# A change to a kernel

A Trainium2 kernel in raw Bass. Each change is traced through the code before it is run; then its result is given, and at the end why.

## The inputs

From the reference program:

~~~python
D_MODEL = 1024
BATCH = 1
SEQ = 1024
DEPTH = 1
DEC_BATCH = 8
DEC_SEQ = 4
PAST_LEN = 2048
PAGE_SIZE = 128
N_HEADS = 8
HEAD_DIM = 64
ATT_WIDTH = N_HEADS * HEAD_DIM
CONV_GROUPS = 8
CONV_GROUP_CH = 64
CONV_CH = CONV_GROUPS * CONV_GROUP_CH
CONV_WIDTH = 3
D_FF = 4 * D_MODEL
Q_BLOCK = 128
EPS = 1e-6
N_MOD = 6
SB_SCALE = 1.0 / math.sqrt(HEAD_DIM)
SB_BIAS_INIT = -8.0
IN_SPLITS = (ATT_WIDTH,) * 3 + (CONV_CH,) * 3 + (D_MODEL,) * 2
IN_WIDTH = sum(IN_SPLITS)
IN_OFFSETS = np.cumsum(IN_SPLITS)[:-1].tolist()
kernel_name = "stickbreak_shortconv_gated_hybrid_step"
_drawn_inputs = setup_inputs
def setup_inputs(seed: int = 0) -> dict:
    key = jax.random.key(seed)
    ks = jax.random.split(key, 24)
    n_pages = PAST_LEN // PAGE_SIZE
    n_used = DEC_BATCH * n_pages
    n_phys = n_used + max(1, n_used // 4)
    f32 = jnp.float32
    nrm = lambda k, s, scale: jax.random.normal(k, s, f32) * scale
    page_table = jax.random.permutation(ks[7], n_phys)[:n_used].reshape(DEC_BATCH, n_pages).astype(jnp.int32)
    return {
        "x_prompt": nrm(ks[0], (BATCH, SEQ, D_MODEL), 1.0),
        "x_sample": nrm(ks[1], (DEC_BATCH, DEC_SEQ, D_MODEL), 1.0),
        "c_prompt": nrm(ks[2], (BATCH, D_MODEL), 1.0),
        "c_sample": nrm(ks[3], (DEC_BATCH, D_MODEL), 1.0),
        "cache_k": nrm(ks[4], (DEPTH, n_phys, PAGE_SIZE, N_HEADS, HEAD_DIM), 1.0),
        "cache_v": nrm(ks[5], (DEPTH, n_phys, PAGE_SIZE, N_HEADS, HEAD_DIM), 1.0),
        "state_conv": nrm(ks[6], (DEPTH, DEC_BATCH, CONV_WIDTH - 1, CONV_CH), 1.0),
        "page_table": page_table,
        "rms_g1": 1.0 + nrm(ks[8], (DEPTH, D_MODEL), 0.02),
        "rms_g2": 1.0 + nrm(ks[9], (DEPTH, D_MODEL), 0.02),
        "w_ada": nrm(ks[10], (DEPTH, D_MODEL, N_MOD * D_MODEL), 0.2 * D_MODEL ** -0.5),
        "b_ada": nrm(ks[11], (DEPTH, N_MOD * D_MODEL), 0.01),
        "w_in": nrm(ks[12], (DEPTH, D_MODEL, IN_WIDTH), D_MODEL ** -0.5),
        "q_norm_g": 1.0 + nrm(ks[13], (DEPTH, HEAD_DIM), 0.02),
        "k_norm_g": 1.0 + nrm(ks[14], (DEPTH, HEAD_DIM), 0.02),
        "sb_bias": SB_BIAS_INIT + nrm(ks[22], (DEPTH, N_HEADS), 0.1),
        "conv_w": nrm(ks[15], (DEPTH, CONV_WIDTH, CONV_CH), CONV_WIDTH ** -0.5),
        "conv_b": nrm(ks[16], (DEPTH, CONV_CH), 0.01),
        "w_att_out": nrm(ks[17], (DEPTH, ATT_WIDTH, D_MODEL), ATT_WIDTH ** -0.5),
        "w_conv_out": nrm(ks[18], (DEPTH, CONV_CH, D_MODEL), CONV_CH ** -0.5),
        "w_o": nrm(ks[19], (DEPTH, D_MODEL, D_MODEL), D_MODEL ** -0.5),
        "w_mlp1": nrm(ks[20], (DEPTH, D_MODEL, D_FF), D_MODEL ** -0.5),
        "w_mlp2": nrm(ks[21], (DEPTH, D_FF, D_MODEL), D_FF ** -0.5),
    }
def setup_inputs(seed=0):
    import zlib
    import numpy as np
    out = dict(_drawn_inputs(seed))
    spreads = {}
    factors = {'cache_k': 8.0,
     'cache_v': 8.0,
     'rms_g2': 8.0,
     'b_ada': 2.856,
     'q_norm_g': 8.0,
     'k_norm_g': 2.93,
     'sb_bias': 8.0,
     'conv_b': 64.0,
     'w_att_out': 8.0,
     'state_conv': 5.905}
    for name, (base, spread) in spreads.items():
        noise = np.random.default_rng([zlib.crc32(name.encode()), seed]).standard_normal(out[name].shape)
        drawn = base * np.exp(spread * noise) if base else spread * noise
        out[name] = __import__('jax').numpy.asarray(drawn.astype(out[name].dtype))
    for name, factor in factors.items():
        out[name] = (out[name] * factor).astype(out[name].dtype)
    return out
~~~

## The kernel

This version passes the check below. Parts that the changes do not touch are left out, as marked.

~~~python
from contextlib import ExitStack
from collections import namedtuple
import numpy as np
import concourse.bass as bass
from concourse import mybir
F32 = mybir.dt.float32
F32R = mybir.dt.float32r
I32 = mybir.dt.int32
ALU = mybir.AluOpType
ACT = mybir.ActivationFunctionType
ds = bass.ds
P = 128
# ... lines 13 to 55 left out
Group = namedtuple("Group", "kind u c bank eng at before")
# ... lines 57 to 123 left out
        both = banks if kind == "s" else (banks[(n - self.base) % len(banks)],)
        before = sorted({self.held[x] for x in both if x in self.held})
# ... lines 126 to 186 left out
        before = u - 6 if u in (12, 13) else 0 if u == 4 else u - 2
# ... lines 188 to 198 left out
    return PLAN.mlp0 + max(i + 1 for i, x in enumerate(HALVES) if x.u == u)
def tiles_before(p):
    return 6 * min(p, PLAIN) + 4 * max(p - PLAIN, 0)
Tile = namedtuple("Tile", "n block half at")
TILES = {1: Tile(0, 0, 0, 1), 4: Tile(1, 1, 1, 2), 5: Tile(2, 0, 1, 1), 6: Tile(3, 1, 0, 0)}
T_AT = {GROUP_OF["m1", 0, 0, 0] + 3 + n: n for n in range(6)}
T_AT.update({GROUP_OF["m2", 0, d, 2]: n for d, n in ((1, 6), (3, 7), (5, 8), (6, 9), (7, 10))})
T_AT[GROUP_OF["s", PLAIN, 1]] = 11
T_HIGH = {GROUP_OF["m1", 1, 1, 1]: 0, GROUP_OF["m1", 1, 1, 2]: 2, GROUP_OF["m2", 0, 0, 2]: 1, GROUP_OF["m2", 0, 6, 2]: 3}
T_NTH = {0: 1, 2: 2, 1: 3, 3: 4}
Step = namedtuple("Step", "p i c n final")
STEPS = []
for _p in range(NPAIR):
    for _i in range(8):
        for _c in range((8 - _i + 3) // 4):
            _n = min(512, SEQ - P * _i - 512 * _c)
            STEPS.append(Step(_p, _i, _c, _n, P * _i + 512 * _c + _n == SEQ))
NSTEP = len(STEPS)
ITEMS = [(g, j) for g in (0, 1) for j in range(-1, PAGES)]
NITEM = len(ITEMS)
TICKS = 51
MIX0 = PLAN.phase["mix"][0]
DENSE_A, DENSE_B, ITEM_AT, TURN_AT, ADA_AT, ADA_TURN_AT = {}, {}, {}, {}, {}, {}
def ticks():
    g, m, n = MIX0, 0, 16
    end = PLAN.phase["merge"][0]
    for k in range(TICKS):
        if g < end:
            DENSE_A[k] = g
            g += 1
        if g < end and (k % 8 in (0, 1, 3, 4, 6) or k >= NSTEP):
            DENSE_B[k] = g
            g += 1
        if k % 4 != 3 and m < NITEM:
            ITEM_AT[k] = m
            m += 1
        if k in ITEM_AT and m > 1:
            TURN_AT[k] = m - 2
        elif m == NITEM and m - 1 not in TURN_AT.values():
            TURN_AT[k] = m - 1
        if k % 3 != 0 and n < 48:
            ADA_AT[k] = n
            ADA_TURN_AT[k + 1] = n
            n += 1
# ... lines 243 to 249 stand in the diff
for _k in range(TICKS):
    if _k in DENSE_A:
        PLACE_OF_GROUP[DENSE_A[_k]] = place(_k, "dense_a")
    if _k in DENSE_B:
        PLACE_OF_GROUP[DENSE_B[_k]] = place(_k, "dense_b")
def raw_order():
    out = [("dense", u) for u in range(14)]
    middle = [(PLACE_OF_GROUP[PLAN.free_at(u) - 1], "dense", u) for u in range(14, 40)]
    middle += [(place(k, "ada"), "ada", m) for k, m in ADA_AT.items()]
    late = [("dense", u) for u in range(40, len(PLAN.where))]
    return out + [(a, b) for _, a, b in sorted(middle)] + late
RAW = raw_order()
RAW_OF = {x: i for i, x in enumerate(RAW)}
NRAW = 3
ADA_FIRST = [m for b in range(DB) for m in (b, DB + b)]
ADA_ORDER = ADA_FIRST + [m for kind, m in RAW if kind == "ada"]
ADA_NTH = {m: i for i, m in enumerate(ADA_ORDER)}
def kv_order():
    out = []
    for k in range(TICKS):
        if k in ITEM_AT and ITEMS[ITEM_AT[k]][1] >= 0:
            out.append(("k", ITEM_AT[k], place(k, "sscore")))
        if k in TURN_AT and ITEMS[TURN_AT[k]][1] >= 0:
            out.append(("v", TURN_AT[k], place(k, "sav")))
    return out
KV = kv_order()
KV_OF = {x[:2]: i for i, x in enumerate(KV)}
NKV = 3
def load_order():
    first = RAW_OF["dense", 14]
    late = RAW_OF["dense", 40]
    out = []
    for i, x in enumerate(RAW):
        if first <= i < late + NRAW:
            kind, n = RAW[i - NRAW]
            if kind == "dense":
                at = PLACE_OF_GROUP[PLAN.free_at(n) - 1] if n >= 14 else -1
            else:
                at = place([k for k, m in ADA_AT.items() if m == n][0], "ada") if n >= 16 else -1
            out.append((at, 0, i))
    for i, (_, _, _) in enumerate(KV):
        out.append((KV[i - NKV][2] if i >= NKV else -1, 1, i))
    return sorted(out)
def program(nc, a):
    ctx = ExitStack()
    with ctx:
# ... lines 296 to 352 left out
        xt = inw("xt", [P, DB, T], F32, at=W)
        wvH = inw("wvH", [P, DB, ATT], F32R, at=sets_at)
        wvL = inw("wvL", [P, DB, ATT], F32R, at=ring_at + 8192)
        rst = inw("rst", [P, T], F32, at=up_at)
        hs = inw("hs", [P, DB, NS], F32, at=gt_at)
        pair = [inw(f"pair{s}", [P, 2, P], F32, at=gt_at + 1024 * (s + 1)) for s in (0, 1)]
        sqx = [put(f"sqx{b}", [P, T], F32, at=hid0 + 4 * T * (DB + b)) for b in range(DB)]
        pre_at = [act8_at + 4 * T * b for b in (7, 6, 0, 1, 2, 3, 4, 5)] + [at_at, at_at + 4096] + [ring_at + 4096 * b for b in range(6)]
        pre = [put(f"pre{n}", [P, 1024], F32, at=at) for n, at in enumerate(pre_at)]
        wxH, wxL = put("wxH", [P, 1024], F32R, at=pre_at[0]), put("wxL", [P, 1024], F32R, at=pre_at[1])
        qsq = [inw(f"qsq{s}", [P, CH], F32, at=at_at + 1408 * s) for s in (0, 1)]
        qrs = [inw(f"qrs{s}", [P, CH], F32, at=at_at + 1408 * (2 + s)) for s in (0, 1)]
        qsqH = inw("qsqH", [P, 2, CH], F32R, at=gt_at)
        qsqL = inw("qsqL", [P, 2, CH], F32R, at=gt_at + 8 * CH)
        oyH = inw("oyH", [P, DB, T], F32R, at=W)
        oyL = inw("oyL", [P, DB, T], F32R, at=W + 4 * DB * T)
        h2H = inw("h2H", [P, DB, T], F32R, at=W)
        h2L = inw("h2L", [P, DB, T], F32R, at=W + 4 * DB * T)
        top[0] = W + 8 * DB * T
        hid_at = (hid0 + 24 * T * 2, top[0])
        sc = [inw(f"sc{s}", [P, CH], F32) for s in range(3)]
        sq = [inw(f"sq{s}", [P, CH], F32) for s in (0, 1)]
        rst2 = inw("rst2", [P, T], F32)
        hs2 = inw("hs2", [P, DB, NS], F32)
        top[0] = hid_at[1] + 16 * T
        smp = [inw(f"smp{s}", [P, NS], F32) for s in (0, 1)]
        s3_at = top[0]
        s3 = inw("s3", [P, 512], F32)
        rel = [put(f"rel{s}", [P, CH], F32, at=tables_at + 4 * CH * s) for s in (0, 1)]
        rsq = [put("rsq0", [P, CH], F32, at=tables_at + 8 * CH), put("rsq1", [P, CH], F32, at=s3_at)]
        acc = (rel[0], rel[1], rsq[0])
        part = [put(f"part{n}", [P, 2, SUB], F32, at=tables_at + 8 * SUB * n if n < 2 else cT_at) for n in range(3)]
        y_samp = put("y_samp", [P, DB, NS], F32, at=ones_at)
        mixH = put("mixH", [P, DB, T], F32R, at=hid0)
        mixL = put("mixL", [P, DB, T], F32R, at=hid0 + 4 * DB * T)
        hidH = [put(f"hidH{s}", [P, 2, T], F32R, at=hid_at[s]) for s in (0, 1)]
        hidL = [put(f"hidL{s}", [P, 2, T], F32R, at=hid_at[s] + 8 * T) for s in (0, 1)]
        tH = [put(f"t{n + 1}H", [P, 4, HALF], F32R, at=hid0 + 16 * T * n) for n in range(3)]
        tL = [put(f"t{n + 1}L", [P, 4, HALF], F32R, at=hid0 + 16 * T * n + 8 * T) for n in range(3)]
        tH.append(h2H[:, 0:4, HALF:T])
        tL.append(h2L[:, 0:4, HALF:T])
        tu = [put(f"t{n + 1}u", [P, 4, HALF], F32, at=hid0 + 16 * T * n) for n in range(3)]
        tf = [put(f"t{n + 1}f", [P, 4, HALF], F32, at=hid0 + 16 * T * n + 8 * T) for n in range(3)]
        tu.append(put("t4u", [P, DB, T], F32, at=W)[:, 0:4, HALF:T])
# ... lines 397 to 403 stand in the diff
            return small[:, b + lo:e if hi is None else b + hi]
        def tb(name, rows=P, lo=0, hi=None):
            b, e = TABLES[name]
            return tables[0:rows, b + lo:e if hi is None else b + hi]
        ident = tb("ident")
        gate_dram = nc.dram_tensor("gate_scratch", (16, P, T), F32).ap()
        yc_dram = nc.dram_tensor("yc_scratch", (CB, P, T), F32).ap()
        S = {n: ctx.enter_context(nc.semaphore(n)) for n in """
            small_in tables_in x_in0 x_in1 x_in2 x_in3 x_in4 x_in5 x_in6 x_in7 consts raw_in0 raw_in1 raw_in2 split pool_step wv_done
            ada_in0 ada_in1 ada_in2 ada_in3 ada_in4 ada_in5 ada_in6 ada_in7 ada_in8 ada_in9 ada_in10 ada_in11 ada_in12
            ada_in13 ada_in14 ada_in15 squares_added csig c_ready split_high gain_ready squares_in_acc ada_copied ada_turned conv_first squares rms_done rstd dense_done bank_dve bank_act dve_step act_step
            ada_done mods_done scaled h_hi h_lo h_sample head_ready qk_sq qk_sq_hi qk_sq_lo qk_sum qk_rs qk_ready kout vout
            z_done beta_done scan_done a_done at_done at_out0 at_out1 av_done o_out
            qb_ready s_z s_beta s_scan s_a s_t s_at s_av s_osel s_g s_o
            kv_in0 kv_in1 kv_in2 spill0 spill1 conv_ready yc_ready tail_ready tail_out
            yc_in split_hi split_lo gate_in0 gate_in1 gate_in2 gate_in3 t1_done mix_add mix_hi mix_lo
            x1_done squares2 rms2_done rstd2 scaled2 h2_hi h2_lo weight_sums t_sum t_hi t_lo hid_sq hid_hi hid_lo y_ready y_out
        """.split()}
        block = ctx.enter_context(nc.Block())
        def chunk(c):
            return slice(c * CH, (c + 1) * CH)
        samp = slice(SEQ, T)
        first_cols = (slice(0, 2 * CH), slice(2 * CH, SEQ))
        QK_N = 24
        V0 = PLAN.phase["v"][0]
        MERGE0, WO0, MLP0 = (PLAN.phase[n][0] for n in ("merge", "wo", "mlp"))
        def two_banks(g):
            return psum[:, GROUPS[g].bank:GROUPS[g].bank + 2, 0:SUB]
        def hid_tile(t, p, j):
            at = HALF * TILES[j].half
            return t[p % 2][:, TILES[j].block, at:at + HALF].rearrange("p (a n) -> p a n", a=2)
        def place_of(i, n=512):
            at = slice(512 * (i % 2), 512 * (i % 2) + n)
            return wh[i // 2 % 2][:, at], wl[i // 2 % 2][:, at]
        def source_of(i, n=512):
            x = HALVES[i]
            if x.what == "S3":
                return s3[:, 0:n]
            at = 512 if x.what in (1, "A12", "S4", "A22") else 0
            return raw[RAW_OF["dense", x.u] % NRAW][:, at:at + n]
        def quarter(which, n, half):
            return (h2H, h2L)[which][:, 4 * n:4 * n + 4, HALF * half:HALF * half + HALF]
        def gate_place(x, part):
            return act8[:, 2 * ((x - 1) % 4) + part, :] if x else gt[part][:, :]
# ... lines 448 to 450 left out
        def _(sp):
            sp.dma_start(small[:, :], a["small"]).then_inc(S["small_in"], 16)
            def load_raw(i):
                kind, n = RAW[i]
                if i >= NRAW:
# ... lines 456 to 458 left out
                    else:
                        sp.wait_ge(S["ada_done"], ADA_NTH[m] + 1)
# ... lines 461 to 497 left out
            sp.wait_ge(S["z_done"], 2 * NSTEP)
# ... lines 499 to 546 left out
        def _(pool):
# ... lines 548 to 601 left out
            for k in range(TICKS):
                if k < NSTEP:
# ... lines 604 to 645 left out
        def _(pe):
# ... lines 647 to 666 left out
            def dense(g, src_h, src_l, kts=range(DB), within=None):
# ... lines 668 to 670 left out
                three(bank[GROUPS[g].bank][:, 0:CH],
                      [(*wcols(u, kt), src_h[:, kt, chunk(c)], src_l[:, kt, chunk(c)]) for kt in kts], within)\
                    .then_inc(S["dense_done"], 1)
            def ada(m, out):
                n = ADA_NTH[m]
# ... lines 676 to 678 left out
                else:
                    i = RAW_OF["ada", m]
# ... lines 681 to 687 left out
            for b in range(0, DB, 2):
                pe.wait_ge(S["squares_added"], b // 2 + 1)
                for c in range(NCH):
                    mm = pe.matmul(bank[c][:, 0:CH], ones[:, :], sqx[b][:, chunk(c)], start=b == 0, stop=b == DB - 2)
# ... lines 692 to 694 left out
            def first_units(kt, groups):
                pe.wait_ge(S["h_lo"], 2 * kt + 1)
                for g in groups:
                    u, c = GROUPS[g].u, GROUPS[g].c
                    out = bank[GROUPS[g].bank][:, 0:CH]
# ... lines 700 to 705 left out
            for kt in range(DB + 2):
# ... lines 707 to 711 left out
                if kt < DB:
                    if kt >= 2:
                        pe.wait_ge(S["mods_done"], 2 * kt - 2)
                    for x, m in enumerate((kt, DB + kt)):
                        ada(m, bank[6 + kt % 2][:, P * x:P * x + P])
                if kt >= 2:
                    first_units(kt - 2, (3, 4, 5))
                if kt < DB:
                    pe.wait_ge(S["ada_copied"], kt + 1)
                    for x in (0, 1):
                        mm = pe.matmul(bank[6 + kt % 2][:, 256 + 16 * x:256 + 16 * x + 9], pair[kt % 2][:, x, :], sm("sel9"), start=True, stop=True)
                    mm.then_inc(S["ada_turned"], 1)
            pe.wait_ge(S["h_sample"], 1)
            pe.wait_ge(S["mods_done"], 16)
            def head_sums(g):
                pe.wait_ge(S["qk_sq_lo"], g + 1)
                if g >= 2:
                    pe.wait_ge(S["qk_rs"], g - 1)
                pe.matmul(bank[6 + g % 2][:, 0:CH], head_r[:, :], qsqH[:, g % 2, :], start=True, stop=False)
                pe.matmul(bank[6 + g % 2][:, 0:CH], head_r[:, :], qsqL[:, g % 2, :], start=False, stop=True)\
                    .then_inc(S["qk_sum"], 1)
            for g in range(6, QK_N):
                dense(g, hH, hL)
                if g == 6:
                    pe.wait_ge(S["head_ready"], 1)
                if g >= 6:
                    head_sums(g - 6)
            pe.wait_ge(S["split"], 12)
            for t in range(9):
                g = V0 + t
                rows = P if t < 8 else NS
                release(g)
                three(bank[GROUPS[g].bank][0:rows, :],
                      [(hH[:, kt, t * P:t * P + rows], hL[:, kt, t * P:t * P + rows], wvH[:, kt, :], wvL[:, kt, :])
                       for kt in range(DB)]).then_inc(S["dense_done"], 1)
                if t < 6:
                    head_sums(QK_N - 6 + t)
            pe.wait_ge(S["qk_ready"], QK_N)
            pe.wait_ge(S["bank_dve"], evictions("mix", "d"))
            pe.wait_ge(S["bank_act"], evictions("mix", "a"))
            def scores(k):
                st = STEPS[k]
                for h in (0, 1):
                    half = slice(HD * h, HD * h + HD)
                    if k:
# ... lines 757 to 762 stand in the diff
                        pe.wait_ge(S["mods_done"], ADA_NTH[ADA_TURN_AT[k - 1]] + 1)
                    at = P * st.i + 512 * st.c
                    pe.matmul(bank[2 + h][:, 0:st.n], act8[half, st.p, P * st.i:P * st.i + P],
                              act8[half, NPAIR + st.p, at:at + st.n], start=True, stop=True).then_inc(S["z_done"], 1)
            def turn(k):
                st = STEPS[k]
                for h in (0, 1):
                    x = 2 * k + h
# ... lines 771 to 778 stand in the diff
            def values(k):
                st = STEPS[k]
                if st.c == 0 and k:
                    pe.wait_ge(S["o_out"], 8 * st.p + st.i)
                pe.wait_ge(S["at_out0"], k + 1)
                pe.wait_ge(S["at_out1"], k + 1)
                for j in range(st.n // P):
                    for h in (0, 1):
                        head = slice((2 * st.p + h) * HD, (2 * st.p + h + 1) * HD)
                        mm = pe.matmul(o_ps[HD * h:HD * h + HD, :], vsb[:, st.i + 4 * st.c + j, head], AT[h][:, j * P:(j + 1) * P],
                                       start=st.c == 0 and j == 0, stop=st.final and j == st.n // P - 1)
                        if j == st.n // P - 1:
                            mm.then_inc(S["av_done"], 1)
            def ada_turn(m, out):
                n = ADA_NTH[m]
                pe.wait_ge(S["ada_copied"], n - 7)
                pe.matmul(out[:, 0:9], ada_y[n % 2][:, :], sm("sel9"), start=True, stop=True).then_inc(S["ada_turned"], 1)
            def sample_scores(m, k):
                g, j = ITEMS[m]
                if m == 0:
                    pe.wait_ge(S["qb_ready"], 1)
                pe.wait_ge(S["beta_done"], min(2 * k + 1, 2 * NSTEP))
                if m:
                    pe.wait_ge(S["s_beta"], m)
                if j >= 0:
                    i = KV_OF["k", m]
                    pe.wait_ge(S[f"kv_in{i % NKV}"], 64 * (i // NKV + 1))
                n = NS if j < 0 else PAGE
                for p in range(NPAIR):
                    for s in range(GRP):
                        keys = act8[:, NPAIR + p, samp] if j < 0 else ring[i % NKV][:, s, p * P:(p + 1) * P]
                        mm = pe.matmul(sz_ps[32 * s:32 * s + 32, 0:n], qb[:, GRP * g + s, 32 * p:32 * p + 32], keys,
                                       start=p == 0, stop=p == NPAIR - 1, tile_position=(0, 32 * s))
                mm.then_inc(S["s_z"], 1)
# ... lines 813 to 820 stand in the diff
            def sample_values(m):
                g, j = ITEMS[m]
                pe.wait_ge(S["s_at"], m + 1)
                if j < 0:
                    if g:
                        pe.wait_ge(S["s_o"], g)
                    pe.matmul(O_ps[:, :], sAT[m % 2][0:NS, :], vsb[0:NS, 8, :], start=True, stop=False).then_inc(S["s_av"], 1)
                    return
                i = KV_OF["v", m]
                pe.wait_ge(S[f"kv_in{i % NKV}"], 64 * (i // NKV + 1))
                for s in range(GRP):
                    mm = pe.matmul(O_ps[32 * s:32 * s + 32, :], sAT[m % 2][:, 32 * s:32 * s + 32], ring[i % NKV][:, s, :],
                                   start=False, stop=j == PAGES - 1, tile_position=(0, 32 * s))
                mm.then_inc(S["s_av"], 1)
            def gather(g):
                pe.wait_ge(S["s_osel"], g + 1)
                if g:
                    pe.wait_ge(S["s_o"], g)
                for p in range(NPAIR):
                    mm = pe.matmul(g_ps[:, 16 * p:16 * p + 16], osel[:, p * P:(p + 1) * P], tb("selG"), start=True, stop=True)
                mm.then_inc(S["s_g"], 1)
            for k in range(TICKS):
                if k < NSTEP:
                    scores(k)
                if k in DENSE_A:
                    dense(DENSE_A[k], hH, hL)
                if k in ADA_TURN_AT:
                    pe.wait_ge(S["beta_done"], min(2 * k + 2, 2 * NSTEP))
# ... lines 849 to 858 stand in the diff
                    pe.wait_ge(S["mods_done"], ADA_NTH[ADA_AT[k]])
                    pe.wait_ge(S["beta_done"], min(2 * k + 2, 2 * NSTEP))
                    ada(ADA_AT[k], ada_ps)
                if k in TURN_AT:
                    sample_values(TURN_AT[k])
                    if ITEMS[TURN_AT[k]][1] == PAGES - 1:
                        gather(ITEMS[TURN_AT[k]][0])
                if 0 < k <= NSTEP:
                    values(k - 1)
            pe.wait_ge(S["at_out0"], NSTEP)
            pe.wait_ge(S["at_out1"], NSTEP)
            for g in range(MERGE0, WO0):
                c = GROUPS[g].c
                if g < MERGE0 + 2 * NCH:
                    pe.wait_ge(S["split_lo"], 2 * c + (1 if GROUPS[g].kind == "ya" else 2))
                dense(g, oyH, oyL, kts=range(4) if GROUPS[g].kind == "ya" else range(4, 8))
            def rms2(c, b):
                n = WO_ORDER.index((b, c))
                if b == 5:
                    pe.wait_ge(S["squares_in_acc"], ADD_NTH[n])
                else:
                    pe.wait_ge(S["squares2"], n + 1)
                pe.matmul(bank[5 + c][:, 0:CH], ones[:, :], acc[c][:, :] if b == 5 else sq[SQ_NTH[n] % 2][:, :],
                          start=b == 5, stop=b == 7).then_inc(S["rms2_done"], 1)
            sums_at = {(18, 4): (0, 5), (19, 4): (0, 6), (20, 4): (0, 7), (21, 4): (1, 5), (22, 4): (1, 6), (22, 7): (1, 7),
                       (23, 4): (2, 5), (25, 3): (2, 6), (25, 6): (2, 7)}
            def sums_within(n):
                return lambda kt: rms2(*sums_at[n, kt]) if (n, kt) in sums_at else None
            pe.wait_ge(S["s_o"], 2)
            for n in range(QK_N):
                if n < 6:
                    pe.wait_ge(S["mix_lo"], 20 + 2 * WO_ORDER[n][1])
                dense(WO0 + n, mixH, mixL, within=sums_within(n))
            def split_done(i):
                pe.wait_ge(S["split"], PLAN.mlp0 + i + 1)
            def m1(g):
                p, q, c = GROUPS[g].c
                i = PLAN.half_at["m1", p, q, 0]
                def ready(kt):
                    pe.wait_ge(S["h2_lo"], DB * c + (c == NCH - 1) + kt + 1)
                split_done(i + 1)
                release(g)
                three(bank[GROUPS[g].bank][:, 0:CH],
                      [(*wcols(i // 2 % 2, kt), h2H[:, kt, chunk(c)], h2L[:, kt, chunk(c)]) for kt in range(DB)],
                      sums_within(24 + g - MLP0) if g < MLP0 + 2 else None, ready if p == 0 and q == 0 else None)\
                    .then_inc(S["dense_done"], 1)
            def tokens(name):
# ... lines 906 to 910 left out
            def winograd(g):
# ... lines 912 to 918 left out
                for t in (0, 1):
                    cols = slice(SUB * t, SUB * t + SUB)
                    mm = three(bank[GROUPS[g].bank + t][:, 0:SUB],
                               [(w[:, kt * P:kt * P + P], wlow[:, kt * P:kt * P + P], y[:, kt, cols], yl[:, kt, cols]) for kt in range(4)])
                mm.then_inc(S["dense_done"], 1)
            def m2(g):
# ... lines 925 to 931 left out
                three(bank[GROUPS[g].bank][:, 0:CH],
# ... lines 933 to 942 left out
        def _(act):
# ... lines 944 to 957 left out
            def first_inverse(c):
                act.wait_ge(S["rms_done"], c + 1)
                mark(act.activation(rst[:, chunk(c)], bank[c][:, 0:CH], ACT.Ln, scale=1.0 / D, bias=eps[:, :]))
                own()
                act.activation(rst[:, chunk(c)], rst[:, chunk(c)], ACT.Exp, scale=-0.5).then_inc(S["rstd"], 1)
            def pair_copy(b):
# ... lines 964 to 966 left out
                act.activation(pair[b % 2][:, :, :].rearrange("p a n -> p (a n)"), bank[6 + b % 2][:, 0:2 * P], ACT.Copy)\
                    .then_inc(S["ada_copied"], 1)
            def first_modulations(b):
                act.wait_ge(S["ada_turned"], b + 1)
                turned = bank[6 + b % 2][:, 256:288]
                act.activation(mods[:, DB + b, :], turned[:, 16:25], ACT.Identity, scale=sm("g1", b, b + 1), bias=gain1[:, b:b + 1])\
                    .then_inc(S["mods_done"], 1)
                act.activation(mods[:, b, :], turned[:, 0:9], ACT.Identity, bias=sm("b_ada", b, b + 1)).then_inc(S["mods_done"], 1)
# ... lines 975 to 1003 left out
            def inverse_qk(g):
# ... lines 1005 to 1007 left out
                mark(act.activation(qrs[g % 2][:, :], bank[6 + g % 2][:, 0:CH], ACT.Ln, scale=1.0 / HD, bias=eps[:, :]))
# ... lines 1009 to 1015 left out
            for t in range(9):
# ... lines 1017 to 1019 left out
                act.activation(vsb[0:rows, t, :], bank[GROUPS[g].bank][0:rows, :], ACT.Copy).then_inc(S["bank_act"], 1)
# ... lines 1021 to 1031 left out
            def probability(k):
                st = STEPS[k]
                for h in (0, 1):
# ... lines 1035 to 1038 left out
                    act.activation(beta[x % 4][:, 1:st.n + 1], bank[2 + h][:, 0:st.n], ACT.Sigmoid,
                                   bias=sm("bias8", 2 * st.p + h, 2 * st.p + h + 1), scale=SCALE).then_inc(S["beta_done"], 1)
            def turned(k):
                n = STEPS[k].n
                act.wait_ge(S["at_done"], 2 * k + 2)
                if k:
                    act.wait_ge(S["av_done"], 2 * k)
                act.activation(AT[1][:, 0:n], bank[5][:, 0:n], ACT.Copy).then_inc(S["at_out1"], 1)
            def sample_probability(m):
# ... lines 1048 to 1051 left out
                act.activation(sbeta[m % 2][:, 1:n + 1], sz_ps[:, 0:n], ACT.Sigmoid, bias=sm("biasrow"), scale=SCALE)\
# ... lines 1053 to 1068 left out
                act.activation(gt[1][:, samp].rearrange("p (b t) -> p b t", b=DEC_B), us[:, :, 2:6], ACT.Identity, scale=w, bias=bias)\
                    .then_inc(S["conv_first"], 1)
            def evict(g, k):
                kind, u, c = GROUPS[g].kind, GROUPS[g].u, GROUPS[g].c
                ps = bank[GROUPS[g].bank][:, 0:CH]
                if kind == "hc":
                    act.wait_ge(S["dense_done"], g + 1)
                    act.activation(gt[0][:, chunk(c)], ps, ACT.Copy).then_inc(S["bank_act"], 1)
                elif kind == "gate":
                    n = u - 24
                    if c == 0 and n >= 2:
                        act.wait_ge(S[f"spill{n % 2}"], 16 * (n // 2 + (CB if n % 2 else 0)))
                    if c == 0 and n == 1:
                        act.wait_ge(S["spill1"], 16 * CB)
                    act.wait_ge(S["dense_done"], g + 1)
                    act.activation(gt[n % 2][:, chunk(c)], ps, ACT.Sigmoid).then_inc(S["bank_act"], 1)
                    if c == NCH - 1 and n < 14:
                        spills[k + 1] = ("gate", n, g)
                elif kind == "C" and c == NCH - 1:
                    firsts[k if DENSE_A.get(k) == g else k + 1] = ((u - 12) // 3, g)
                elif kind == "B" and c == NCH - 1:
                    spills[k + 1] = ("yc", (u - 12) // 3, g)
            def spill(what, n, g):
                if what == "gate":
                    act.wait_ge(S["bank_act"], GROUPS[g].at)
                    act.dma_start(gate_dram[n], gt[n % 2][:, :]).then_inc(S[f"spill{n % 2}"], 16)
                else:
                    act.wait_ge(S["yc_ready"], n + 1)
                    act.dma_start(yc_dram[n], gt[1][:, :]).then_inc(S["spill1"], 16)
            def split_hi(c):
                act.wait_ge(S["o_out"], 8 * NPAIR)
                act.wait_ge(S["s_o"], 2)
                act.activation(oyH[:, 0:NPAIR, chunk(c)], act8[:, 0:NPAIR, chunk(c)], ACT.Copy).then_inc(S["split_hi"], 1)
                act.wait_ge(S["yc_in"], 16 * CB)
                act.activation(oyH[:, NPAIR:DB, chunk(c)], act8[:, NPAIR:DB, chunk(c)], ACT.Copy).then_inc(S["split_hi"], 1)
            for k in range(TICKS):
                if k < NSTEP:
                    probability(k)
                if k in spills:
                    spill(*spills[k])
                if k in firsts:
                    convolve_first(*firsts.pop(k))
                if k > NSTEP:
                    split_hi(k - NSTEP - 1)
# ... lines 1113 to 1122 stand in the diff
                if k in firsts:
                    convolve_first(*firsts.pop(k))
            act.wait_ge(S["tail_ready"], 1)
            act.dma_start(a["tail"], tail[:, :, :]).then_inc(S["tail_out"], 16)
            split_hi(2)
            act.preload_act_table_set("natural_log_exp_and_others")
            for n, (b, c) in enumerate(MERGE_ORDER):
                split_high(MERGE0 + 2 * n)
                split_high(MERGE0 + 2 * n + 1)
                act.wait_ge(S["mix_add"], n + 1)
                act.activation(mixH[:, MERGE_BLOCKS[b], chunk(c)], gate_place(b, 0)[:, chunk(c)], ACT.Copy).then_inc(S["mix_hi"], 1)
            def square2(n):
                b, c = WO_ORDER[n]
                act.wait_ge(S["x1_done"], n + 1)
                out = acc[c]
                if b:
                    x = SQ_NTH[n]
                    out = sq[x % 2]
                    if x >= 2 and SQ_USERS[x - 2] in ADD_NTH:
                        act.wait_ge(S["squares_in_acc"], ADD_NTH[SQ_USERS[x - 2]])
                    elif x >= 2:
                        act.wait_ge(S["rms2_done"], SUM_NTH[SQ_USERS[x - 2]])
                act.activation(out[:, :], act8[:, b, chunk(c)], ACT.Square).then_inc(S["squares2"], 1)
            def inverse2(c):
                act.wait_ge(S["rms2_done"], 3 * c + 3)
                mark(act.activation(rst2[:, chunk(c)], bank[5 + c][:, 0:CH], ACT.Ln, scale=1.0 / D, bias=eps[:, :]))
                own()
                act.activation(rst2[:, chunk(c)], rst2[:, chunk(c)], ACT.Exp, scale=-0.5).then_inc(S["rstd2"], 1)
            seen = [0]
            def second_hi(c, blocks):
                for b in blocks:
                    seen[0] += 1
                    act.wait_ge(S["scaled2"], seen[0])
                    if b is None:
                        act.activation(h2H[:, :, samp], hs2[:, :, :], ACT.Copy).then_inc(S["h2_hi"], 1)
                        continue
                    n = CH if c < 2 else LASTP
                    act.activation(h2H[:, b, c * CH:c * CH + n], sc[(DB * c + b) % 3][:, 0:n], ACT.Identity,
                                   bias=mods[:, 24 + b, 0:1]).then_inc(S["h2_hi"], 1)
            freed = {}
            for i in range(len(HALVES)):
                freed.setdefault(PLAN.half_free(i) - 1, []).append(i)
            def half_high(g):
                for i in freed.get(g, ()):
# ... lines 1167 to 1204 left out
            def plain(g, x):
# ... lines 1206 to 1209 left out
                act.activation(rel[x % 2][:, :], bank[GROUPS[g].bank][:, 0:CH], ACT.Relu).then_inc(S["bank_act"], 1)
# ... lines 1211 to 1239 left out
        def _(dve):
# ... lines 1241 to 1269 left out
            def ada_copy(m, ps):
                n = ADA_NTH[m]
                dve.wait_ge(S["ada_done"], n + 1)
                dve.wait_ge(S["ada_turned"], max(n - 9, 8))
                cp(ada_y[n % 2][:, :], ps).then_inc(S["ada_copied"], 1)
            def modulation(m, ps):
                dve.wait_ge(S["ada_turned"], ADA_NTH[m] - 7)
# ... lines 1277 to 1315 left out
            for g in range(QK_N + 4):
                if g < QK_N:
                    dve.wait_ge(S["dense_done"], g + 1)
                    cp(qk_block(g), bank[GROUPS[g].bank][:, 0:CH]).then_inc(S["bank_dve"], 1)
# ... lines 1320 to 1342 left out
            def keep_and_scan(k):
                st = STEPS[k]
                for h in (0, 1):
                    x = 2 * k + h
                    dve.wait_ge(S["beta_done"], x + 1)
# ... lines 1348 to 1374 left out
            def turned(k):
                n = STEPS[k].n
                dve.wait_ge(S["at_done"], 2 * k + 1)
                if k:
                    dve.wait_ge(S["av_done"], 2 * k - 1)
                cp(AT[0][:, 0:n], bank[4][:, 0:n]).then_inc(S["at_out0"], 1)
            def sample_turned(m):
                g, j = ITEMS[m]
                dve.wait_ge(S["s_t"], m + 1)
                if m >= 2:
                    dve.wait_ge(S["s_av"], m - 1)
                if j < 0:
                    tt(sAT[m % 2][0:NS, :], st_ps[0:NS, :], tb("newvalid", NS, P * g, P * g + P), ALU.mult).then_inc(S["s_at"], 1)
                else:
                    cp(sAT[m % 2][:, :], st_ps[:, :]).then_inc(S["s_at"], 1)
            def out_block(k):
                st = STEPS[k]
                dve.wait_ge(S["av_done"], 2 * k + 2)
                cp(act8[:, st.p, P * st.i:P * st.i + P], o_ps).then_inc(S["o_out"], 1)
# ... lines 1394 to 1407 left out
                dve.wait_ge(S["conv_first"], 2 * cb + 2)
                mark(stt(y, up[:, 1:SEQ + 1], w(1), y, ALU.mult, ALU.add))
                mark(stt(ys, us[:, :, 1:5], w(1), ys, ALU.mult, ALU.add))
                mark(cp(tail[:, cb, 0:2], up[:, 0:2]))
                own()
                mark(stt(y, up[:, 0:SEQ], w(2), y, ALU.mult, ALU.add))
                mark(stt(ys, us[:, :, 0:4], w(2), ys, ALU.mult, ALU.add))
                ends = cp(tail[:, cb, 2:18].rearrange("p (b j) -> p b j", j=2), us[:, :, 0:2])
                if cb == CB - 1:
                    ends.then_inc(S["tail_ready"], 1)
                else:
                    mark(ends)
            def evict(g):
                kind, u, c = GROUPS[g].kind, GROUPS[g].u, GROUPS[g].c
                ps = bank[GROUPS[g].bank][:, 0:CH]
                cb = (u - 12) // 3
                if kind == "C":
                    dve.wait_ge(S["dense_done"], g + 1)
                    dve.wait_ge(S["bank_act"], GROUPS[g - NCH].at)
                    if c < NCH - 1:
                        tt(up[:, chunk(c)], ps, gt[0][:, chunk(c)], ALU.mult).then_inc(S["bank_dve"], 1)
                        return
                    mark(cp(us[:, :, 4:6], sm("hist", 16 * cb, 16 * cb + 16).rearrange("p (b j) -> p b j", j=2)))
                    mark(tt(up[:, c * CH:SEQ], ps[:, 0:LASTP], gt[0][:, c * CH:SEQ], ALU.mult))
                    tt(us[:, :, 0:4], by_sequence(ps[:, LASTP:CH]), by_sequence(gt[0][:, samp]), ALU.mult)\
                        .then_inc(S["bank_dve"], 1)
                elif kind == "B":
                    if c == 0:
                        dve.wait_ge(S["bank_dve"], GROUPS[g - 1].at)
                        convolve(cb)
                    dve.wait_ge(S["dense_done"], g + 1)
                    own()
                    tt(gt[1][:, chunk(c)], ps, gt[1][:, chunk(c)], ALU.mult).then_inc(S["bank_dve"], 1)
                    if c == NCH - 1:
                        dve.wait_ge(S["bank_dve"], GROUPS[g].at)
                        dve.sem_inc(S["yc_ready"], 1)
            def split_lo(c):
                for n, blocks in enumerate((slice(0, NPAIR), slice(NPAIR, DB))):
                    dve.wait_ge(S["split_hi"], 2 * c + n + 1)
                    tt(oyL[:, blocks, chunk(c)], act8[:, blocks, chunk(c)], f(oyH[:, blocks, chunk(c)]), ALU.subtract)\
                        .then_inc(S["split_lo"], 1)
            for k in range(TICKS):
                if k < NSTEP:
                    keep_and_scan(k)
                late = k in DENSE_A and GROUPS[DENSE_A[k]].kind == "B" and GROUPS[DENSE_A[k]].c == 0
                if k in DENSE_A and not late:
                    evict(DENSE_A[k])
                if k in ADA_TURN_AT:
# ... lines 1456 to 1465 stand in the diff
                    evict(DENSE_B[k])
                if k in ADA_AT:
                    ada_copy(ADA_AT[k], ada_ps)
                if k in TURN_AT and TURN_AT[k] in (PAGES, NITEM - 1):
                    sample_out(TURN_AT[k] // (PAGES + 1))
                    sample_gathered(TURN_AT[k] // (PAGES + 1))
                if 0 < k <= NSTEP and STEPS[k - 1].final:
                    out_block(k - 1)
            for c in range(NCH):
                split_lo(c)
            def merged(n):
                b, c = MERGE_ORDER[n]
                if c == 0 and b:
                    dve.wait_ge(S[f"gate_in{(b - 1) % 4}"], 32 * ((b - 1) // 4 + 1))
                if c == 0 and b == 0:
                    dve.wait_ge(S["bank_act"], evictions("merge", "a"))
                for part in (0, 1):
                    g = MERGE0 + 2 * n + part
                    x = gate_place(b, part)[:, chunk(c)]
                    dve.wait_ge(S["dense_done"], g + 1)
                    tt(x, bank[GROUPS[g].bank][:, 0:CH], x, ALU.mult).then_inc(S["bank_dve"], 1)
                dve.wait_ge(S["bank_dve"], GROUPS[MERGE0 + 2 * n + 1].at)
                x = gate_place(b, 0)[:, chunk(c)]
                tt(x, x, gate_place(b, 1)[:, chunk(c)], ALU.add).then_inc(S["mix_add"], 1)
            def merged_lo(n):
                b, c = MERGE_ORDER[n]
                dve.wait_ge(S["mix_hi"], n + 1)
                x = MERGE_BLOCKS[b]
                tt(mixL[:, x, chunk(c)], gate_place(b, 0)[:, chunk(c)], f(mixH[:, x, chunk(c)]), ALU.subtract)\
                    .then_inc(S["mix_lo"], 1)
            for n in range(NCH * DB):
                merged(n)
                if n:
                    merged_lo(n - 1)
            merged_lo(NCH * DB - 1)
            def gated_add(g, col, b, c, before, done=None):
                ps = bank[GROUPS[g].bank]
                dve.wait_ge(S["dense_done"], g + 1)
                dve.wait_ge(S["bank_dve"], before)
                x = act8[:, b, c * CH:c * CH + (CH if c < 2 else LASTP)]
                one = stt(x, ps[:, 0:CH if c < 2 else LASTP], mods[:, col, 0:1], x, ALU.mult, ALU.add)
                if c < 2:
                    one.then_inc(S["bank_dve"], 1)
                    return
# ... lines 1510 to 1629 left out
            def add_m2(g):
                p, d, c = GROUPS[g].c
                ps, gate = bank[GROUPS[g].bank], mods[:, 40 + d, 0:1]
# ... lines 1633 to 1788 left out
~~~

## The check

Each version is built for the chip and then run in the instruction-level simulator with its race detector on. The run must end, and the outputs must be finite and agree with the reference within bounds. A version can fail by a data race, a semaphore race, a deadlock, NaN or inf, wrong values, a read of memory that it has not written, or a refusal by the build. The simulator fills memory that was never written with NaN and refuses most reads of bytes that still belong to an earlier tile.

## Change 1, to the kernel above

~~~diff
--- before.py
+++ after.py
@@ -243,7 +243,7 @@
     assert g == end and m == NITEM and n == 48, (g, end, m, n)
     assert sorted(TURN_AT.values()) == list(range(NITEM)), TURN_AT
 ticks()
-SLOTS = ("scores", "dense_a", "sturn", "sscore", "turn", "dense_b", "ada", "sav", "av")
+SLOTS = ("scores", "dense_a", "sturn", "turn", "sscore", "dense_b", "ada", "sav", "av")
 def place(k, what):
     return k * len(SLOTS) + SLOTS.index(what)
 PLACE_OF_GROUP = {}
@@ -397,7 +397,7 @@
         tf.append(put("t4f", [P, DB, T], F32, at=W + 4 * DB * T)[:, 0:4, HALF:T])
         psum = ctx.enter_context(nc.psum_tensor("psum", [P, 8, 512], F32))
         bank = [psum[:, b, :] for b in range(8)]
-        sz_ps, ada_ps, st_ps, o_ps = bank[2][:, 0:P], bank[3][:, 0:P], bank[4][:, 0:P], bank[6][:, 0:P]
+        sz_ps, ada_ps, st_ps, o_ps = bank[2][:, 0:P], bank[3][:, 0:P], bank[2][:, P:2 * P], bank[6][:, 0:P]
         O_ps, g_ps = bank[7], bank[7][:, 0:64]
         def sm(name, lo=0, hi=None):
             b, e = SMALL[name]
@@ -757,6 +757,8 @@
                         pe.wait_ge(S["beta_done"], 2 * (k - 1) + h + 1)
                     if h == 0 and k - 1 in ITEM_AT:
                         pe.wait_ge(S["s_beta"], ITEM_AT[k - 1] + 1)
+                    if h == 0 and k - 1 in TURN_AT:
+                        pe.wait_ge(S["s_at"], TURN_AT[k - 1] + 1)
                     if h == 1 and k - 1 in ADA_AT:
                         pe.wait_ge(S["ada_copied"], ADA_NTH[ADA_AT[k - 1]] - 7)
                     if h == 1 and k - 1 in ADA_TURN_AT:
@@ -771,8 +773,6 @@
                     pe.wait_ge(S["a_done"], x + 1)
                     if k:
                         pe.wait_ge(S[f"at_out{h}"], k)
-                    if h == 0 and k + 1 in TURN_AT:
-                        pe.wait_ge(S["s_at"], TURN_AT[k + 1] + 1)
                     for j in range(st.n // P):
                         mm = pe.transpose(bank[4 + h][:, j * P:(j + 1) * P], beta[x % 4][:, 1 + j * P:1 + (j + 1) * P], ident)
                     mm.then_inc(S["at_done"], 1)
@@ -813,8 +813,7 @@
             def sample_turn(m, k):
                 n = NS if ITEMS[m][1] < 0 else PAGE
                 pe.wait_ge(S["s_a"], m + 1)
-                if k >= 2:
-                    pe.wait_ge(S["at_out0"], min(k - 1, NSTEP))
+                pe.wait_ge(S["beta_done"], min(2 * k + 1, 2 * NSTEP))
                 if m:
                     pe.wait_ge(S["s_at"], m)
                 pe.transpose(st_ps[0:n, :], sbeta[m % 2][:, 1:n + 1], ident).then_inc(S["s_t"], 1)
@@ -849,10 +848,10 @@
                     ada_turn(ADA_TURN_AT[k], ada_ps)
                 if k in TURN_AT:
                     sample_turn(TURN_AT[k], k)
+                if 0 < k <= NSTEP:
+                    turn(k - 1)
                 if k in ITEM_AT:
                     sample_scores(ITEM_AT[k], k)
-                if 0 < k <= NSTEP:
-                    turn(k - 1)
                 if k in DENSE_B:
                     dense(DENSE_B[k], hH, hL)
                 if k in ADA_AT:
@@ -1113,10 +1112,10 @@
                 if k in DENSE_A:
                     evict(DENSE_A[k], k)
                     split_high(DENSE_A[k])
+                if 0 < k <= NSTEP:
+                    turned(k - 1)
                 if k in ITEM_AT:
                     sample_probability(ITEM_AT[k])
-                if 0 < k <= NSTEP:
-                    turned(k - 1)
                 if k in DENSE_B:
                     evict(DENSE_B[k], k)
                     split_high(DENSE_B[k])
@@ -1456,10 +1455,10 @@
                     modulation(ADA_TURN_AT[k], ada_ps[:, 0:9])
                 if k in TURN_AT:
                     sample_turned(TURN_AT[k])
+                if 0 < k <= NSTEP:
+                    turned(k - 1)
                 if k in ITEM_AT:
                     sample_scan(ITEM_AT[k])
-                if 0 < k <= NSTEP:
-                    turned(k - 1)
                 if late:
                     evict(DENSE_A[k])
                 if k in DENSE_B:
~~~

### Trace

1. Hunks in order.
   - `SLOTS`: "turn" and "sscore" swap.
   - `st_ps` moves from `bank[4][:, 0:P]` to `bank[2][:, P:2 * P]`.
   - `scores` gains a wait `s_at >= TURN_AT[k - 1] + 1` for h == 0.
   - `turn` loses its `s_at` wait.
   - `sample_turn` replaces its `at_out0` wait with `beta_done >= min(2 * k + 1, 2 * NSTEP)`.
   - PE, ACT and DVE each run the turn of step k-1 before the sample scores, probability or scan.

2. Schedule numbers. NPAIR is 4. For i = 0..3 there are two chunks and for i = 4..7 one, so 12 steps a pair and NSTEP = 48. NITEM is 2 * 17 = 34. Items go to ticks with k % 4 != 3: item 0 at tick 0, item 1 at tick 1, item 33 at tick 44. Turn 0 is at tick 1, turn 1 at tick 2, turn 32 at tick 44, turn 33 at tick 45. All of these lie below tick 48.

3. SLOTS. The sscore index goes from 3 to 4, still after sturn (2) and before dense_b (5). The printed uses of `place` name dense_a, dense_b, ada, sscore and sav, whose relative order is unchanged. The load order stays as it was.

4. Does the new transpose destroy scores that ACT still reads? `scores(k)` writes bank 2 up to column 512, and ACT reads it for h = 0 with x = 2k, bringing `beta_done` to 2k+1. At tick 1 `sample_turn` waits for 3, at tick 45 for 91. Both are the exact count, so the h = 0 scores have been read.

5. Does it meet the previous tick's `sz_ps` read? Tick k's `scores` waits `s_beta >= ITEM_AT[k - 1] + 1` before writing bank 2, and `sample_turn(k)` follows on PE. At tick 3 there is neither item nor turn, so tick 4 needs nothing from it; tick 3's `scores` waited for item 2. Closed.

6. Does the next `scores` overwrite `st_ps` too early? `scores(46)` waits `s_at >= 34` for turn 33 at tick 45. DVE's `sample_turned` at tick 45 precedes its `keep_and_scan(46)`, so the wait forms no ring. Bank 4 no longer has a sample user, so the wait removed from `turn` guarded nothing that remains there; `at_out0` and `at_out1` still guard banks 4 and 5.

7. Ring check for the reorder. DVE at tick k: `sample_turned`, `turned(k - 1)`, `sample_scan`. PE: `sample_turn`, `turn(k - 1)`, `sample_scores`. ACT: `turned(k - 1)`, `sample_probability`. Each consumer follows the same order as its producer, and `s_a` for turn m belongs to an item of an earlier tick. No printed cycle.

8. Bank 2 within one tick. Tick 2: PE issues `pe.transpose(st_ps[0:n, :], ...)` for turn 1 with n = 128, filling columns 128..255 over all partitions, and increments `s_t` to 2. DVE then runs `cp(sAT[m % 2][:, :], st_ps[:, :])`, a read of bank 2. PE meanwhile goes on to `turn(1)` and `sample_scores(2, 2)`, whose matmuls write `sz_ps[32 * s:32 * s + 32, 0:n]`, bank 2 columns 0..127, four quadrants. What holds those matmuls behind the DVE copy?

9. The waits in between. `turn(1)` needs `a_done` 3 and 4, and `at_out0`, `at_out1` at 2, which are tick 1's `turned(1)`-side increments at most. `sample_scores` needs `beta_done >= 5`, `s_beta >= 2` and a `kv_in`. `beta_done` and `s_beta` come from ACT, `kv_in` from loads. None is `s_at >= 2`. On DVE nothing stands between `sample_turned` and `turned(k - 1)`, and the latter needs `at_done` from this same `turn`, so `a_done` cannot come from later DVE work. The lines that increment `a_done` are left out; no printed line makes them depend on `s_at`.

10. Correction to step 9: `at_out0 >= k` inside `turn(k)` with k = 1 means 1, not 2, satisfied by `turned(0)` at tick 1. That is weaker still. The old code had `s_at >= TURN_AT[k + 1] + 1` in `turn`, but after `sample_scores`, with `st_ps` in another bank; the deleted wait is the only one that would now have stood between the two accesses.

11. Do disjoint columns save it? The Trainium skill's page on PSUM says that two engines on the same bank and 32-partition quadrant collide even at disjoint columns, raise an error and mostly spoil the reader's data. After `s_z`, ACT's read of `sz_ps` may also overlap the DVE read, and that page counts reads against reads.

12. Weighing. Step 8's pair recurs on nearly every item tick: a PE write and a DVE read of bank 2 with nothing ordering them. Values by address would be right and no ring exists, so the forecast is a PSUM bank conflict, reported as a race between `sample_turned` and `sample_scores`.

Verdict before the run: it fails with a data race (chance of passing: 14 in 100).

### Result

The version failed with a data race.

~~~text
PsumBankConflict: PSUM bank conflict (core 0): DVE READ(psum) and the earlier PE WRITE(psum) both use PSUM bank 2, partitions 0-31, and nothing orders them: the earlier instruction is PE instruction #1102 and engine DVE is only synchronized with PE instructions through #1089.
Prior Instruction I-6548 :  PE Matmult out=[dt.float32@psum_set+1024:[[4096, 32], [1, 128]]] in=[dt.float32@ring0_91_set+128:[[2048, 128], [1, 128]], dt.float32@qb_84_set+32:[[1280, 128], [1, 32]]] start_tensor_calc=False stop_tensor_calc=False tile_size=(128, 32) tile_position=(0, 0) 
Current Instruction I-21118 : DVE TensorTensor wait:S[s_t]>=1 out=[dt.float32@sAT0_89_set:[[128, 32], [1, 128]]] in=[dt.float32@psum_set+1152:[[4096, 32], [1, 128]], dt.float32@tables_50_set+835:[[1115, 32], [1, 128]]] op=AluOpType.mult  update:S[s_at]++1
~~~

## Trying a fix

Step 8 found it. The DVE read is turn 0's at tick 1 (`S[s_t]>=1`, offset 1152); PE #1102, at 1024, is item 1's `sample_scores`. DVE is synchronized only through #1089. That function needs the tick's `s_at` count; `scores` waits only a tick later.

~~~diff
--- before.py
+++ after.py
@@ -801,4 +801,6 @@
                 if m:
                     pe.wait_ge(S["s_beta"], m)
+                if k in TURN_AT:
+                    pe.wait_ge(S["s_at"], TURN_AT[k] + 1)
                 if j >= 0:
                     i = KV_OF["k", m]
~~~

The DVE read of `st_ps` now ends before any `sz_ps` matmul of that tick, and so before ACT's `sz_ps` read. Turn 33 has no item at tick 45; `scores(46)` covers it. The new risk is a ring, but DVE reaches `sample_turned` before `turned` and `sample_scan`, and its printed waits need only earlier PE work. Left-out Pool and scan lines could still hide a second fault. Chance of passing: 88 in 100.

The patched version passed the check.

The pass confirms that `sample_scores` lacked the `s_at` wait; the patched version was not run on a chip. The patch cures the fault: the DVE read of `st_ps` ends before the matmuls start. The bank move and the reorder stay. No ring through the left-out lines appeared.

## Why change 1 failed

The skill's PSUM page gives the rule: two engines on one bank and 32-partition quadrant must be ordered, even at disjoint columns. Before the change `st_ps` lay in bank 4, which `sample_scores` did not touch, and the `s_at` wait in `turn` guarded that bank.

On a chip, the skill page says such an overlap raises `PSUM_COLLISION` and mostly gives the reader wrong data; not run there.

The trace in hindsight. The forecast was right, and for the real cause. Step 8 decided it, with steps 9 and 10 ruling out the waits between; it traced tick 2, while the message reports the same pair at tick 1.

Step 9 is false in "`at_out0`, `at_out1` at 2": `turn(1)` waits for 1, as step 10 corrects. Its "tick 1's `turned(1)`-side increments" is also false, since tick 1 runs `turned(0)`.

Step 9 rested on left-out `a_done` lines; the message settles that doubt at tick 1: it puts the PE write before the DVE read and says that nothing orders them, so `a_done` did not hold PE behind that read.

Step 11's second suspicion, ACT reading `sz_ps` during the DVE read of `st_ps`, is not in the message. The patched version orders those two reads as well: `s_z` now rises only after `sample_scores` has waited for that tick's `s_at`.

To carry over. When a PSUM tile moves into a bank that already has users, check that each write and read of the tile is ordered, by a wait or a chain of waits, against every access that a different engine makes to the same bank and 32-partition quadrant; disjoint columns do not separate them.
